# Hybrid HGRN and retention transformer layer for prompt and sample tokens

A Trainium2 kernel in raw Bass, and a series of changes to it. Each change is traced through the code, then its result is given.

The kernel runs one layer on 512 prompt tokens and 8 sample tokens, kept side by side as TT = 520 columns. It normalises the input, runs its weight products section by section (A to H, and V), mixes it through an HGRN and a retention branch, and ends with the FFN and the last gates. SP streams weight tiles into `raw`, ScalarE makes the rounded part `whi`, DVE the remainder `wlo`, and PE multiplies them into the PSUM tensors `acc`, while `lvb`, `ob` and `mb` carry transposes, scores and small sums. At the start PE transposes the raw rows through `lvb` for `xstg` and the normalised rows `xnr` through the five banks of `x_bank`, from which ScalarE and DVE build `xah` and `xal`. All order between engines comes from counted semaphores such as `lv_free`, `misc_full`, `misc_free`, `xa_lo` and `vec_ready`.

## The inputs

The reference program's inputs, by name, type and shape:

~~~text
x_prompt: float32 [1, 512, 1024]
x_sample: float32 [8, 1, 1024]
state_hgrn: float32 [1, 8, 8, 64, 64]
state_ret: float32 [1, 8, 4, 128, 128]
state_conv: float32 [1, 8, 2, 2816]
p_prompt: float32 [1, 1, 512, 256]
p_sample: float32 [1, 8, 1, 256]
lb_logits: float32 [2, 512]
w_in: float32 [1, 1024, 6144]
g_mix: float32 [1, 1024]
g_hg_out: float32 [1, 512]
g_ret_out: float32 [1, 512]
w_br_hg: float32 [1, 512, 1024]
w_br_ret: float32 [1, 512, 1024]
w_out: float32 [1, 1024, 1024]
g_ffn: float32 [1, 1024]
w_up: float32 [1, 1024, 5632]
conv_w: float32 [1, 3, 2816]
conv_b: float32 [1, 2816]
w_down: float32 [1, 2816, 1024]
g_ple: float32 [1, 1024]
w_ple: float32 [1, 256, 1024]
w_ple_gate: float32 [1, 1024, 1024]
g_final: float32 [1024]
~~~

## The kernel

This version passes the check below. Parts that the changes do not touch are left out, as marked.

~~~python
import concourse.bass as bass
from concourse import mybir
from contextlib import ExitStack
NT = 512
NS = 8
TT = NT + NS
HT = TT // 2
DM = 1024
DC = DM // 128
CH = 128
NCH = NT // CH
LV = 7
FF = 2816
FC = FF // 128
PD = 256
EPS = 1e-6
WMAX = FC // 2 * 128
YSPLIT = 384
SEC = dict(A=(0, 0, 2), V=(8, 8, 10), B=(16, 16, 18), C=(32, 32, 34), D=(48, 48, 50), E=(56, 64, 66),
           F=(64, 72, 74), G=(108, 116, 118), H=(124, 132, 126))
SIZE = dict(A=1024, V=1024, B=1024, C=1024, D=1024, E=1024, F=1024, G=WMAX, H=1280)
M_B, M_C, M_F, M_G = 3, 19, 35, 36
L_C, L_F, L_S, L_H, L_Y = 8, 16, 18, 24, 26
MERGES = LV + 1
class Steps:
    def __init__(self, eng, sem, after=None):
        self.eng, self.sem, self.base, self.k, self.it, self.per = eng, sem, 0, 0, 0, 0
        self.after = after
    def loop(self, it, per):
        self.base, self.k, self.it, self.per = self.base + self.k, 0, it, per
    def end(self, rounds):
        assert self.k == self.per, (self.k, self.per)
        self.base, self.k, self.it, self.per = self.base + rounds * self.per, 0, 0, 0
    def __call__(self, ins):
        ins.then_inc(self.sem, 1)
        self.k += 1
        self.eng.wait_ge(self.sem, self.it * self.per + (self.base + self.k))
        if self.after:
            self.after()
def hybrid_layer(nc, x_prompt, x_sample, state_hgrn, state_ret, state_conv, p_prompt, p_sample,
# ... lines 41 to 45 left out
    ALU, ACT = mybir.AluOpType, mybir.ActivationFunctionType
    MUL, ADD, SUB = ALU.mult, ALU.add, ALU.subtract
    KSCALE = float(128 ** -0.5)
    def tiles(w):
        return w[0].rearrange("(c p) (t n) -> p c t n", p=128, n=128)
    win_v, wbh_v, wbr_v, wout_v = tiles(w_in), tiles(w_br_hg), tiles(w_br_ret), tiles(w_out)
    wup_v, wdn_v, wpl_v, wpg_v = tiles(w_up), tiles(w_down), tiles(w_ple), tiles(w_ple_gate)
    COL = {n: i for n, i in zip(("hq", "hf", "hi", "hg", "rq", "rk", "rv", "rg"), range(0, 32, 4))}
    COL.update(ga=32, gb=40)
    xt_dram = nc.dram_tensor("x_transposed", [128, DC, TT], fp).ap()
    vs_dram = nc.dram_tensor("sample_values", [2, NS, 512], fp).ap()
    base = (nc.sbuf_base + 31) // 32 * 32
    def at(name, shape, off, dt=fp):
        size = 4
        for n in shape[1:]:
            size *= n
        assert off + size <= 212832, (name, off + size)
        return nc.alloc_sbuf_tensor_at(name, shape, dt, offset=base + off)
    class Region:
        def __init__(self, start, stop):
            self.at, self.stop = start, stop
        def __call__(self, name, shape, dt=fp):
            size = 4
            for n in shape[1:]:
                size *= n
            t = at(name, shape, self.at, dt)
            self.at += (size + 31) // 32 * 32
            assert self.at <= self.stop, (name, self.at, self.stop)
            return t
    r = Region(0, 33792)
    raw = [r(f"raw{i}", [128, WMAX]) for i in range(2)]
    whi = [r(f"whi{i}", [128, WMAX], fr) for i in range(2)]
    wlo = [r(f"wlo{i}", [128, WMAX], fr) for i in range(2)]
    r = Region(33792, 49152)
    NCST = consts.shape[1]
    CST0 = r.at
    cst = r("cst", [128, NCST])
    msk = r("msk", [128, LV * 64], u32)
    ones128 = r("ones128", [128, 128])
    ones1024 = r("ones1024", [128, 128])
    vc = r("vc", [128, 136])
    lbt = r("lbt", [128, 6, 4])
    eps = r("eps", [128, 1])
    ssx = r("ssx", [128, 8])
    ot = r("ot", [128, 512])
    ident = cst[:, offs["ident"]:offs["ident"] + 128]
    blk64 = cst[:, offs["blk64"]:offs["blk64"] + 128]
    headsel = cst[:, offs["headsel"]:offs["headsel"] + 2]
    cosT = cst[:, offs["cos"]:offs["cos"] + TT]
# ... lines 95 to 103 left out
    XA_END = 82432
# ... lines 105 to 113 left out
    sfull = r("sfull", [128, 8, CH])
    khat = r("khat", [128, 512])
    vhg = r("vhg", [128, NCH, 512])
    v8h = r("v8h", [NS, 512])
    AG0 = r.at
    ghg = r("ghg", [128, 4, TT])
    AR0 = r.at
    kr = r("kr", [128, 4, TT])
    vr = r("vr", [128, NCH, 512])
    v8r = r("v8r", [NS, 512])
    grt = r("grt", [128, 4, TT])
    vst = r("vst", [128, 512])
    tl = [None] + [r(f"tl{i}", [128, 4, CH >> i]) for i in range(1, LV + 1)]
    sbd = r("sbd", [128, 4, 128])
    qz = r("qz", [128, 2, NS])
    sq = r("sq", [128, 512])
    rs = r("rs", [128, 512])
    vb = r("vb", [128, 1024])
    ks8 = r("ks8", [128, 8])
    qs8 = r("qs8", [128, 8])
    sqs = r("sqs", [128, 16])
    rss = r("rss", [128, 16])
    smp = r("smp", [128, 2, NS])
    one = r("one", [128, 1])
    T0 = r.at
    xs = [r(f"xs{i}", [128, TT]) for i in range(2)]
    hiT = r("hiT", [128, TT])
    sg = [r(f"sg{i}", [128, TT]) for i in range(2)]
    r = Region(T0, r.at)
    kst = r("kst", [128, 4, CH])
    qst = r("qst", [128, 4, CH])
    qd = r("qd", [128, 4, CH])
    prb = r("prb", [128, 4, CH])
    r = Region(T0 + 10400, 212832)
    ktk = at("ktk", [128, 512], r.at)
    sgf = r("sgf", [128, TT])
    rst = r("rst", [128, 4, 128])
    ss = at("ss", [128, 8, 64], r.at)
    zq = [at(f"zq{i}", [128, 4, 2, CH // 2], o)
          for i, o in enumerate((T0 + 10400, r.at + 2048, r.at - 2048, T0 + 3 * TT * 4))]
    rsm = r("rsm", [128, 8, 128])
    r = Region(G0, 212832)
    xtok = at("xtok", [128, 5, DM], G1)
    xnr = r("xnr", [128, 5, DM])
    dg = r("dg", [NS, NS])
    vrow = r("vrow", [128, 2, 128])
    xstg = at("xstg", [128, DC, TT], AR0)
    xsm = at("xsm", [128, DC, NS], AR0 + 16640 + 2048)
    gab = at("gab", [128, 2 * DC, TT], G1)
    assert G1 + 16 * TT * 4 <= AG0
    ahh = at("ahh", [128, 4, TT], G0 + 4 * TT * 4, fr)
    ahl = at("ahl", [128, 4, TT], G0, fr)
    arh = at("arh", [128, 4, TT], G0 + 8 * TT * 4, fr)
    arl = at("arl", [128, 4, TT], AG0, fr)
    A0, B0, H0 = 49152, 49152 + 91520, 49152 + 91520 + 33280
    r = Region(A0, B0)
    ach = r("ach", [128, FC, TT], fr)
# ... lines 171 to 197 left out
    tp = r("tp", [128, TT])
    yT = r("yT", [128, DC, TT])
    ytok = r("ytok", [128, 5, DM])
    rt = r("rt", [128, 5])
    ctx = ExitStack()
    with ctx:
        def sem(name):
            return ctx.enter_context(nc.semaphore(name))
        acc = [ctx.enter_context(nc.psum_tensor(f"acc{i}", [128, 2, 512], fp)) for i in range(2)]
        lvb = ctx.enter_context(nc.psum_tensor("lvb", [128, 2, 512], fp))
        ob = ctx.enter_context(nc.psum_tensor("ob", [128, 512], fp))
        mb = ctx.enter_context(nc.psum_tensor("mb", [128, 512], fp))
        raw_loaded = [sem(f"raw_loaded{i}") for i in range(2)]
        hi_ready = sem("hi_ready")
        lo_ready = sem("lo_ready")
        part_done = sem("part_done")
        acc_free = [sem(f"acc_free{i}") for i in range(2)]
        lv_full = sem("lv_full")
        zq_ready = sem("zq_ready")
        sc_full = sem("sc_full")
        merged = sem("merged")
        lv_free = [sem(f"lv_free{i}") for i in range(2)]
        misc_full = sem("misc_full")
        misc_free = sem("misc_free")
        ident_loaded = sem("ident_loaded")
        const_loaded = sem("const_loaded")
        vec_loaded = sem("vec_loaded")
        x_loaded = [sem(f"x_loaded{i}") for i in range(5)]
        set_up = sem("set_up")
        x_sq = sem("x_sq")
        x_root = sem("x_root")
        x_scale = sem("x_scale")
        x_norm = sem("x_norm")
        x_diag = sem("x_diag")
        x_tile = sem("x_tile")
        xa_hi = sem("xa_hi")
        xa_lo = sem("xa_lo")
        vec_ready = sem("vec_ready")
        lb_exp = sem("lb_exp")
        xt_stored = sem("xt_stored")
        sig_ready = sem("sig_ready")
        f_done = sem("f_done")
        swapped = sem("swapped")
        rot_done = sem("rot_done")
        prep = sem("prep")
        o_ready = sem("o_ready")
        v_full = sem("v_full")
        v_taken = sem("v_taken")
        smp_staged = sem("smp_staged")
# ... lines 247 to 295 left out
        def unit(sec, k, it):
            return it * 4 + (SEC[sec][0] + k)
        def parts(sec, k, it, per=4):
            return it * per + (SEC[sec][1] + k)
        def tidx(sec, k, it, per=4):
            return it * (per // 2) + (SEC[sec][2] + k) // 2
        def two(ap):
            return ap.rearrange("p (a b) -> p a b", a=2)
        def ps2(t, lo=0, hi=128):
            return acc[t % 2][lo:hi, :, 0:HT]
        def m4(ap):
            return ap.rearrange("p (a b) -> p a b", a=4)
        def state(h2):
            return sbd[64 * h2:64 * h2 + 64, :, 64 * h2:64 * h2 + 64]
        def x_bank(j):
            return (lvb[:, 0, :], lvb[:, 1, :], ob[:], acc[1][:, 0, :], acc[1][:, 1, :])[j % 5]
        block = ctx.enter_context(nc.Block())
        @block.sync
        def _(sp):
            xp = x_prompt[0].rearrange("(i p) n -> p i n", p=128)
            sp.dma_start(xtok[0:NS, 4, :], x_sample[:, 0, :]).then_inc(x_loaded[4], 16)
            for i in range(NCH):
                sp.dma_start(xtok[:, i, :], xp[:, i, :]).then_inc(x_loaded[i], 16)
            for src, b, row in ((g_mix[0], 0, 8), (lb_logits, 0, 0), (g_ffn[0], 0, 16), (g_ple[0], 0, 24),
                                (g_final, 0, 32), (g_hg_out[0], 0, 40), (g_ret_out[0], 0, 44),
                                (conv_w[0], 1, 0), (conv_b[0], 1, 66)):
                rows = src.rearrange("(c p) -> c p", p=128) if len(src.shape) == 1 \
                    else src.rearrange("i (c p) -> (i c) p", p=128)
                sp.dma_start(vrow[row:row + rows.shape[0], b, :], rows).then_inc(vec_loaded, 16)
            def load(sec, k, it, srcs):
                u = unit(sec, k, it)
                sp.wait_ge(lo_ready, u + 1)
                if len(srcs) == 1:
                    n = (srcs[0].shape[1] + 1) // 2
                    srcs = [srcs[0][:, 0:n], srcs[0][:, n:]]
                at0 = 0
                for src in srcs:
                    n = src.shape[1]
                    dst = raw[k % 2][:, at0 * 128:(at0 + n) * 128].rearrange("p (c n) -> p c n", n=128)
                    sp.dma_start(dst, src).then_inc(raw_loaded[k % 2], 16)
                    at0 += n
# ... lines 337 to 340 left out
            for b in range(2):
                sp.wait_ge(lv_free[b], 4)
            sp.wait_ge(misc_free, 1)
            sp.dma_start(xt_dram, xstg[:]).then_inc(xt_stored, 16)
            with sp.Fori(0, 4) as it:
                for k, n in enumerate(("rq", "rk", "rv", "rg")):
# ... lines 347 to 353 left out
            sp.wait_ge(h_loaded, 16)
            sp.dma_start(ptok[:, 0:NCH, :], p_prompt[0, 0].rearrange("(i p) n -> p i n", p=128)).then_inc(p_loaded, 16)
            sp.dma_start(ptok[0:NS, 4, :], p_sample[0, :, 0, :]).then_inc(p_loaded, 16)
            sp.dma_start(conv_sample[0, :, 0, :], state_conv[0, :, 1, :]).then_inc(stored, 16)
# ... lines 358 to 366 left out
            for it in range(2):
                for k in range(4):
                    load("H", k, it, [wpg_v[:, :, it * 4 + k, :], wpl_v[:, :, it * 4 + k, :]])
                if it == 0:
                    for b in range(2):
                        sp.wait_ge(lv_free[b], L_H // 2)
                    sp.dma_start(conv_prompt[0, 0], csr[0:2, :]).then_inc(stored, 16)
                    sp.dma_start(conv_sample[0, :, 1, :], csr[2:10, :]).then_inc(stored, 16)
# ... lines 375 to 387 left out
        def _(pe):
            def taken():
                pe.sem_inc(pe_passed, 1)
            def level(n):
                return lvb[:, n % 2, :]
            def wait_level(base, k, it, per):
                pe.wait_ge(lv_free[k % 2], it * (per // 2) + (base + k) // 2)
            def wait_misc(base, k, it, per):
                pe.wait_ge(misc_free, it * per + (base + k))
            def product(sec, k, it, slot, tile, chunks, w0, xh, xl, first=True, last=True, tper=4,
                        wait_unit=True, chunk_wait=None, into=None):
                if wait_unit:
                    pe.wait_ge(hi_ready, unit(sec, k, it) + 1)
# ... lines 401 to 419 left out
            pe.wait_ge(x_loaded[4], 16)
            for j in range(DC):
                mm = pe.transpose(mb[:, j * 8:j * 8 + 8], xtok[0:NS, 4, j * 128:(j + 1) * 128],
                                  ident[0:NS, 0:NS])
            mm.then_inc(misc_full, 1)
            def raw_rows(n):
                i = n // 2
                pe.wait_ge(x_loaded[i], 16)
                pe.wait_ge(lv_free[n % 2], n // 2)
                for q in range(4):
                    j = 4 * (n % 2) + q
                    mm = pe.transpose(level(n)[:, q * 128:(q + 1) * 128], xtok[:, i, j * 128:(j + 1) * 128], ident)
                mm.then_inc(lv_full, 1)
            for n in range(4):
                raw_rows(n)
            pe.wait_ge(vec_loaded, 16 * 9)
            pe.wait_ge(misc_free, 1)
            pe.transpose(mb[:, 0:48], vrow[0:48, 0, :], ident[0:48, 0:48])
            pe.transpose(mb[:, 48:136], vrow[0:88, 1, :], ident[0:88, 0:88]).then_inc(misc_full, 1)
            for b in range(2):
                pe.wait_ge(lv_free[b], 2)
            def x_columns(i, j):
                return pe.transpose(x_bank(j)[:, i * 128:(i + 1) * 128], xnr[:, i, j * 128:(j + 1) * 128], ident)
            for i in range(NCH):
                pe.wait_ge(x_norm, i + 1)
                for j in range(5):
                    mm = x_columns(i, j)
                    if i == NCH - 1:
                        mm.then_inc(x_tile, 1)
                if i == 1:
                    pe.wait_ge(x_diag, 1)
                    pe.wait_ge(misc_free, 2)
                    for q in range(DC):
                        mm = pe.matmul(mb[:, q * 8:q * 8 + 8], xtok[0:NS, 4, q * 128:(q + 1) * 128],
                                       dg[0:NS, 0:NS], start=True, stop=True)
                    mm.then_inc(misc_full, 1)
            for j in range(5, DC):
                pe.wait_ge(xa_lo, j - 5 + 2)
                for i in range(NCH):
                    mm = x_columns(i, j)
                mm.then_inc(x_tile, 1)
            pe.sem_inc(v_full, 1)
            def v_transposes():
                for i in range(NCH):
                    mm = pe.transpose(lvb[:, 0, i * 128:(i + 1) * 128], hiT[:, i * 128:(i + 1) * 128], ident)
                mm.then_inc(v_full, 1)
                pe.transpose(lvb[0:NS, 1, 0:128], hiT[:, NT:TT], ident).then_inc(v_full, 1)
            for it in range(2):
                for k in range(4):
                    product("A", k, it, k % 2, k, C8, 0, xah, xal,
                            chunk_wait=(lambda c: pe.wait_ge(xa_lo, c + 2)) if it == 0 and k == 0 else None)
                    if it == 0:
                        raw_rows(k + 4)
            for b in range(2):
                pe.wait_ge(lv_free[b], 4)
            with pe.Fori(0, 2) as it:
                for k in range(4):
# ... lines 477 to 500 left out
            def halves(k, it, between):
                product("B", k, it, k % 2, k, range(4), 0, xah, xal, last=False)
                between()
                product("B", k, it, k % 2, k, range(4, 8), 4, xah, xal, first=False, wait_unit=False)
            with pe.Fori(0, 4) as it:
                def first_scores():
                    pe.wait_ge(v_taken, it * 2 + 9)
                    scores(0, it)
# ... lines 509 to 533 left out
                def head_squares():
                    pe.wait_ge(sq_ready, it + 1)
                    wait_misc(M_B, 2, it, 4)
                    pe.matmul(mb[:], blk64, sq[:], start=True, stop=True).then_inc(misc_full, 1)
                    pe.wait_ge(acc_free[0], tidx("B", 2, it) + 1)
                    v_transposes()
# ... lines 540 to 550 left out
            with pe.Fori(0, 4) as it:
# ... lines 552 to 564 left out
                for b in range(2):
                    pe.wait_ge(lv_free[b], it + L_C // 2 + 1)
                pe.wait_ge(o_free, it + 5)
                pe.wait_ge(staged, it * 2 + 2)
# ... lines 569 to 610 left out
            def mean_square(n):
                pe.wait_ge(p_lo, 3)
                pe.wait_ge(ssq_ready, 8 * (n + 1) + 1)
                for b in range(2):
                    pe.wait_ge(lv_free[b], (L_F, L_H)[n] // 2)
                    pe.matmul(lvb[:, b, 0:HT], ones1024[:], ssq[:, b * HT:(b + 1) * HT],
                              start=True, stop=True).then_inc(lv_full, 1)
            pe.wait_ge(st_loaded, 16)
            wait_misc(M_F, 0, 0, 0)
# ... lines 620 to 630 left out
            def half_sum(k, it):
                if k < 2:
                    pe.wait_ge(ac_lo, FC // (2 - k) + 1)
                product("G", k, it, k % 2, k // 2, range(11 * (k % 2), 11 * (k % 2) + 11), 0, ach, acl,
                        first=k % 2 == 0, last=k % 2 == 1, tper=2)
            def conv_rows(n):
                pe.wait_ge(lv_free[n % 2], L_S // 2 + n // 2)
                for j in range(4 * n, min(4 * n + 4, FC)):
                    mm = pe.transpose(lvb[0:10, n % 2, (j % 4) * 128:(j % 4 + 1) * 128], cs[:, j, :], ident)
                mm.then_inc(lv_full, 1)
# ... lines 641 to 649 left out
            def wait_bank(n):
                pe.wait_ge(lv_free[n % 2], L_Y // 2 + n // 2)
            def y_tile(j, n):
                pe.wait_ge(y_ready, j + 1)
                pe.wait_ge(ys_taken, j // 4)
                pe.transpose(ob[0:NS, (j % 4) * 128:(j % 4 + 1) * 128], yT[:, j, NT:TT], ident)
                wait_bank(n)
                for i in range(NCH):
                    mm = pe.transpose(lvb[:, n % 2, i * 128:(i + 1) * 128], yT[:, j, i * 128:(i + 1) * 128], ident)
                mm.then_inc(lv_full, 1)
            for j in range(DC):
                it, k = j // 4, j % 4
                if j == 0:
                    def wait_tile(c):
                        if c == 6:
                            mean_square(1)
                        pe.wait_ge(xb_lo, 8 + c + 1)
                if j == 1:
                    for b in range(2):
                        pe.wait_ge(lv_free[b], L_Y // 2)
                product("H", k, it, k % 2, 2 * k, C8, 0, xbh, xbl, tper=8,
                        chunk_wait=wait_tile if j == 0 else None, into=lvb if j == 1 else None)
                product("H", k, it, k % 2, 2 * k + 1, range(2), 8, pxh, pxl, tper=8, wait_unit=False)
                if j == 1:
# ... lines 674 to 676 left out
            def token_sums(t, last):
                for i in (0, 4, 1, 2, 3):
                    n = 128 if i < 4 else NS
                    mm = pe.matmul(mb[0:n, i:i + 1], t[:, i * 128:i * 128 + n], ones1024[:, 0:1],
                                   start=not last and i == 0, stop=last and i == 3)
                return mm
# ... lines 683 to 685 left out
            pe.wait_ge(sq_last, 1)
            token_sums(tg, True).then_inc(misc_full, 1)
            y_tile(7, 7)
        @block.scalar
        def _(act):
# ... lines 691 to 693 left out
            def taken():
                act.sem_inc(act_passed, 1)
            def hi(sec, k, it, size=None):
                act.wait_ge(raw_loaded[k % 2], it * 64 + 32 * ((SEC[sec][0] + k) // 2 + 1))
                n = size or SIZE[sec]
                act.activation(whi[k % 2][:, 0:n], raw[k % 2][:, 0:n], ACT.Copy).then_inc(hi_ready, 1)
            def done(sec, k, it, per=4):
                act.wait_ge(part_done, parts(sec, k, it, per) + 1)
            def ahead(sec, k, it, nxt=None):
                if k < 2:
                    hi(sec, k + 2, it)
                elif nxt is None:
                    hi(sec, k - 2, it + 1)
                else:
                    hi(nxt, k - 2, 0)
            act.dma_start(cst[:, 0:offs["cos"]], consts[:, 0:offs["cos"]]).then_inc(ident_loaded, 16)
            act.wait_ge(set_up, 4)
            act.activation(ssx[:, 5:6], eps[:], ACT.Sqrt)
            for q, i in enumerate((4, 0, 1, 2, 3)):
                n = 128 if i < 4 else NS
                act.wait_ge(x_loaded[i], 16)
                act.activation(xnr[0:n, i, :], xtok[0:n, i, :], ACT.Square,
                               accum_out=ssx[0:n, i:i + 1]).then_inc(x_sq, 1)
                act.wait_ge(x_sq, q + 1)
                act.activation(ssx[0:n, i:i + 1], ssx[0:n, i:i + 1], ACT.Sqrt, bias=eps[0:n],
                               scale=1.0 / DM).then_inc(x_root, 1)
            act.dma_start(cst[:, offs["cos"]:], consts[:, offs["cos"]:]).then_inc(const_loaded, 16)
            act.dma_start(msk[:], masks).then_inc(const_loaded, 16)
            hi("A", 0, 0)
            act.wait_ge(misc_free, 3)
            act.activation(xah[:, :, NT:TT], xsm[:], ACT.Copy).then_inc(xa_hi, 1)
            for j in range(DC):
                act.wait_ge(x_tile, j + 1)
                act.activation(xah[:, j, 0:NT], x_bank(j), ACT.Copy,
                               scale=vc[:, 8 + j:9 + j]).then_inc(xa_hi, 1)
            hi("A", 1, 0)
            act.wait_ge(vec_ready, 1)
            act.activation(lbt[:, 1:3, :], lbt[:, 1:3, :], ACT.Exp).then_inc(lb_exp, 1)
            act.sem_inc(v_taken, 1)
            for it in range(2):
                for k in range(4):
                    done("A", k, it)
                    ahead("A", k, it, "V" if it else None)
                    if k % 2 == 0:
                        act.activation(two(sg[k // 2][:]), ps2(0), ACT.Sigmoid).then_inc(sig_ready, 1)
# ... lines 739 to 741 left out
            with act.Fori(0, 2) as it:
                for k in range(4):
# ... lines 744 to 748 left out
                    else:
# ... lines 750 to 752 left out
                        cols = bass.ds(it * 256 + 128 * (k // 2), 128)
                        act.activation(vhg[:, :, cols], m4(lvb[:, 0, :]), ACT.Copy).then_inc(v_taken, 1)
                        act.wait_ge(v_full, it * 4 + (k + 2))
                        taken()
                        act.activation(v8h[:, cols], lvb[0:NS, 1, 0:128], ACT.Copy).then_inc(v_taken, 1)
            def chunk(t, c):
                return t[:, :, bass.ds(c * CH, CH)]
            def branch_hi(t, it, n):
                act.wait_ge(a_done, it + (n + 1))
                taken()
                act.activation(chunk(t, it), m4(ot[:]), ACT.Copy).then_inc(ah_hi, 1)
            def pad_queries(l, it):
                act.wait_ge(prep, it * 8 + (l + 1))
                if l >= 4:
                    act.wait_ge(sc_full, it * LV + (l - 3))
                taken()
                hb = 1 << l
                for p in range(2):
                    rows = slice(64 * p, 64 * p + 64)
                    src = lq[l % 4][rows].rearrange("k c (b two h) -> k c b two h", two=2, h=hb)[:, :, :, 1, :]
                    dst = zq[l % 4][rows, :, p, :].rearrange("k c (b h) -> k c b h", h=hb)
                    ins = act.activation(dst, src, ACT.Copy)
                ins.then_inc(zq_ready, 1)
# ... lines 776 to 780 left out
            def hgrn_chunk(it, last=False):
# ... lines 782 to 789 left out
                for k, scale in ((0, 1.0), (1, KSCALE)):
# ... lines 791 to 796 left out
                    if k == 0:
                        act.wait_ge(vs_stored, 16)
                        for h2 in range(2):
                            v = vs_dram[0, :, bass.ds(it * 128 + 64 * h2, 64)]
                            act.dma_start(vb[64 * h2:64 * h2 + 64, 0:512].rearrange("k (b v) -> k b v", b=NS),
                                          v.unsqueeze(0).broadcast_to([64, NS, 64])).then_inc(vb_loaded, 16)
                        for l in range(4, LV):
                            pad_queries(l, it)
                    else:
                        act.wait_ge(misc_full, it * 4 + (M_B + 1))
                        act.activation(khat[:], mb[:], ACT.Copy).then_inc(misc_free, 1)
                done("B", 2, it)
                ahead("B", 2, it, "C" if last else None)
# ... lines 810 to 815 left out
                act.wait_ge(o_ready, it + 1)
                act.activation(sq[:], ob[:], ACT.Square).then_inc(sq_ready, 1)
                act.wait_ge(misc_full, it * 4 + (M_B + 3))
                act.activation(rs[:], mb[:], ACT.Sqrt, bias=eps[:]).then_inc(misc_free, 1)
                act.wait_ge(v_full, it * 2 + 10)
                taken()
                act.activation(vr[:, :, bass.ds(it * 128, 128)], m4(lvb[:, 0, :]), ACT.Copy).then_inc(v_taken, 1)
                act.wait_ge(v_full, it * 2 + 11)
                taken()
                act.activation(v8r[:, bass.ds(it * 128, 128)], lvb[0:NS, 1, 0:128], ACT.Copy).then_inc(v_taken, 1)
                if not last:
                    for l in range(4):
# ... lines 828 to 896 left out
            def residual(sec, tile, it, per, gain):
                j = it * per + tile
                act.wait_ge(acc_free[tile % 2], tidx(sec, tile, it, per) + 1)
                taken()
                act.activation(xbh[:, j, :], hT[:, j, :], ACT.Copy,
                               scale=vc[:, bass.ds(j + gain, 1)]).then_inc(xb_hi, 1)
            def inverse_rms(n):
                act.wait_ge(lv_full, (L_F, L_H)[n] + 2)
                for b in range(2):
                    act.activation(rstd[:, b * HT:(b + 1) * HT], lvb[:, b, 0:HT], ACT.Sqrt,
                                   bias=eps[:]).then_inc(lv_free[b], 1)
            with act.Fori(0, 2) as it:
                for k in range(4):
# ... lines 910 to 912 left out
            act.wait_ge(misc_full, M_F + 1)
            act.activation(stT[:].rearrange("p a b -> p (a b)"), mb[:, 0:FC * 16], ACT.Copy).then_inc(misc_free, 1)
            inverse_rms(0)
            def ffn(it, nxt=None):
                for k in range(4):
                    done("F", k, it)
                    ahead("F", k, it, nxt)
                    if k % 2 == 0:
# ... lines 921 to 923 left out
                        act.activation(cv[:, 0:NT], ab[k // 2][:, 0:NT], ACT.Identity,
                                       scale=vc[:, bass.ds(it * 2 + (48 + k // 2), 1)],
                                       bias=vc[:, bass.ds(it * 2 + (48 + 3 * FC + k // 2), 1)]).then_inc(c_first, 1)
                        act.wait_ge(c_ready, it * 2 + (k // 2 + 1))
                        act.activation(cv[:], cv[:], ACT.Gelu_apprx_tanh).then_inc(gelu_ready, 1)
# ... lines 929 to 935 left out
            def down(it, nxt=None):
                for k in range(4):
                    done("G", k, it)
                    ahead("G", k, it, nxt)
                    if k % 2:
                        residual("G", k // 2, it, 2, 24)
                    if nxt and k < 3:
                        w = min(512, FF - 2 * k * 512)
                        act.wait_ge(lv_full, L_S + 2 * k + 1)
                        act.activation(csr[:, 2 * k * 512:2 * k * 512 + w], lvb[0:10, 0, 0:w],
                                       ACT.Copy).then_inc(lv_free[0], 1)
            with act.Fori(0, 3) as it:
                down(it)
            down(3, "H")
            inverse_rms(1)
            def y_copy(j, n):
                act.wait_ge(lv_full, L_Y + n + 1)
                act.activation(ytok[:, 0:NCH, j * 128:(j + 1) * 128], m4(lvb[:, 0, :]), ACT.Copy)\
                    .then_inc(lv_free[0], 1)
            for j in range(DC):
                it, k = j // 4, j % 4
# ... lines 957 to 964 left out
                act.wait_ge(h_new, j + 2)
                act.activation(yT[:, j, :], hT[:, j, :], ACT.Copy, scale=vc[:, 32 + j:33 + j]).then_inc(y_ready, 1)
                if j % 2:
                    y_copy(j - 1, j - 1)
            act.wait_ge(misc_full, M_G + 1)
            act.activation(rt[:, 0:4], mb[:, 0:4], ACT.Sqrt, bias=eps[:])
            act.activation(rt[0:NS, 4:5], mb[0:NS, 4:5], ACT.Sqrt, bias=eps[0:NS]).then_inc(misc_free, 1)
            act.wait_ge(rt_ready, 1)
            act.wait_ge(lv_free[1], L_Y // 2 + 3)
            act.wait_ge(ys_taken, 1)
            for i in range(5):
# ... lines 976 to 979 left out
        def _(dve):
            def taken():
                dve.sem_inc(dve_passed, 1)
# ... lines 983 to 986 left out
            def lo(sec, k, it):
                dve.wait_ge(hi_ready, unit(sec, k, it) + 1)
                n = SIZE[sec]
                dve.tensor_tensor(wlo[k % 2][:, 0:n], raw[k % 2][:, 0:n], whi[k % 2][:, 0:n].bitcast(fp),
                                  SUB).then_inc(lo_ready, 1)
            def done(sec, k, it, per=4):
                dve.wait_ge(part_done, parts(sec, k, it, per) + 1)
            def ahead(sec, k, it, nxt=None):
                if k < 2:
                    lo(sec, k + 2, it)
                elif nxt is None:
                    lo(sec, k - 2, it + 1)
                else:
                    lo(nxt, k - 2, 0)
            dve.wait_ge(misc_full, 1)
            dve.tensor_copy(xstg[:, :, NT:TT], mb[:, 0:64].rearrange("p (a b) -> p a b", b=NS)).then_inc(misc_free, 1)
            def x_copy(n):
                dve.wait_ge(lv_full, n + 1)
                h, i = n % 2, n // 2
                dve.tensor_copy(xstg[:, 4 * h:4 * h + 4, i * 128:(i + 1) * 128], m4(lvb[:, h, :])).then_inc(lv_free[h], 1)
            def token_scale(i, q):
                n = 128 if i < 4 else NS
                dve.wait_ge(x_root, q + 1)
                dve.reciprocal(ssx[0:n, i:i + 1], ssx[0:n, i:i + 1]).then_inc(x_scale, 1)
                dve.wait_ge(x_scale, q + 1)
                if i < 4:
                    dve.tensor_scalar(xnr[:, i, :], xtok[:, i, :], ssx[:, i:i + 1], None, MUL).then_inc(x_norm, 1)
            token_scale(4, 0)
            dve.tensor_scalar(dg[0:NS, 0:NS], ident[0:NS, 0:NS], ssx[0:NS, 4:5], None, MUL).then_inc(x_diag, 1)
            x_copy(0)
            token_scale(0, 1)
            x_copy(1)
            x_copy(2)
            token_scale(1, 2)
            x_copy(3)
            token_scale(2, 3)
            token_scale(3, 4)
            dve.wait_ge(misc_full, 2)
            dve.tensor_copy(vc[:], mb[:, 0:136]).then_inc(misc_free, 1)
            dve.wait_ge(misc_free, 2)
            step(dve.tensor_tensor(lbt[:, 0, :], vc[:, 0:4], vc[:, 4:8], ALU.max))
            step(dve.tensor_tensor(lbt[:, 1, :], vc[:, 0:4], lbt[:, 0, :], SUB))
            dve.tensor_tensor(lbt[:, 2, :], vc[:, 4:8], lbt[:, 0, :], SUB).then_inc(vec_ready, 1)
            dve.wait_ge(misc_full, 3)
            dve.tensor_tensor(xsm[:], mb[:, 0:64].rearrange("p (a b) -> p a b", b=NS),
                              vc[:, 8:16].unsqueeze(2).broadcast_to([128, DC, NS]), MUL).then_inc(misc_free, 1)
            lo("A", 0, 0)
            dve.wait_ge(xa_hi, 1)
            dve.tensor_tensor(xal[:, :, NT:TT], xsm[:], xah[:, :, NT:TT].bitcast(fp), SUB).then_inc(xa_lo, 1)
            for j in range(DC):
                dve.wait_ge(xa_hi, j + 2)
                dve.scalar_tensor_tensor(xal[:, j, 0:NT], x_bank(j), vc[:, 8 + j:9 + j],
                                         xah[:, j, 0:NT].bitcast(fp), MUL, SUB).then_inc(xa_lo, 1)
            lo("A", 1, 0)
            dve.wait_ge(lb_exp, 1)
            step(dve.tensor_tensor(lbt[:, 5, :], lbt[:, 1, :], lbt[:, 2, :], ADD))
            step(dve.reciprocal(lbt[:, 5, :], lbt[:, 5, :]))
            step(dve.tensor_tensor(lbt[:, 3, :], lbt[:, 1, :], lbt[:, 5, :], MUL))
            step(dve.tensor_scalar(lbt[:, 4, :], lbt[:, 3, :], -1.0, 1.0, MUL, ADD))
            for it in range(2):
                for k in range(4):
                    done("A", k, it)
                    ahead("A", k, it, "V" if it else None)
                    if it == 0:
                        x_copy(k + 4)
                    j = it * 2 + k // 2
                    if k % 2 == 0:
                        dve.wait_ge(sig_ready, it * 2 + (k // 2 + 1))
                        dve.tensor_tensor(two(qT[:, j, :]), ps2(0), two(sg[k // 2][:]), MUL).then_inc(acc_free[0], 1)
                    else:
                        dve.wait_ge(acc_free[1], tidx("A", k, it) + 1)
                        dve.tensor_scalar(fT[:, j, :], sgf[:], lbt[:, 4, bass.ds(it * 2 + k // 2, 1)],
                                          lbt[:, 3, bass.ds(it * 2 + k // 2, 1)], MUL, ADD).then_inc(f_done, 1)
            with dve.Fori(0, 2) as it:
                for k in range(4):
# ... lines 1062 to 1071 left out
            def merge(use, it):
                for n in (2 * use, 2 * use + 1):
# ... lines 1074 to 1076 left out
                    if n == LV:
                        dve.copy_predicated(
                            sfull[:], ident.bitcast(u32).unsqueeze(1).broadcast_to([128, 8, CH]),
                            lvb[:, 1, 0:8].unsqueeze(2).broadcast_to([128, 8, CH])).then_inc(merged, 1)
                        continue
                    hb = 1 << n
# ... lines 1083 to 1087 left out
            def rotate(dst, k, it):
                step(dve.tensor_tensor(xs[k][:], xs[k][:], sinT, MUL))
                dve.wait_ge(acc_free[k], tidx("B", k, it) + 1)
                dve.tensor_tensor(dst, dst, xs[k][:], ADD).then_inc(rot_done, 1)
            def chunk(t, c):
                return t[:, :, bass.ds(c * CH, CH)]
            def gate_outputs(gate, it, n, per=1):
                step(dve.reciprocal(rs[:], rs[:]))
                dve.wait_ge(ah_lo, it * per + (n + 1))
                dve.tensor_tensor(ot[:], ob[:], rs[:], MUL).then_inc(o_free, 1)
                dve.wait_ge(o_free, it + (n + 2))
                dve.tensor_tensor(m4(ot[:]), m4(ot[:]), chunk(gate, it), MUL).then_inc(a_done, 1)
            def branch_lo(t_lo, t_hi, it, n):
                dve.wait_ge(ah_hi, it + (n + 1))
                dve.tensor_tensor(chunk(t_lo, it), m4(ot[:]), chunk(t_hi, it).bitcast(fp), SUB).then_inc(ah_lo, 1)
            with dve.Fori(0, 4) as it:
                step.loop(it, 6)
# ... lines 1105 to 1132 left out
                for h2 in range(2):
                    mine = slice(64 * h2, 64 * h2 + 64)
                    grown = dve.tensor_tensor(state(h2), state(h2),
                                              mb[mine, 0:256].rearrange("p (c v) -> p c v", c=4), ADD)
                grown.then_inc(misc_free, 1)
                dve.wait_ge(misc_free, it * 4 + (M_B + 3))
                gate_outputs(ghg, it, 0)
                done("B", 3, it)
# ... lines 1141 to 1145 left out
                taken()
                dve.tensor_copy(qT[:, it, NT:TT], mb[:, 0:NS]).then_inc(misc_free, 1)
                branch_lo(ahl, ahh, it, 0)
            step.end(4)
            dve.wait_ge(misc_free, M_C)
            with dve.Fori(0, 4) as it:
                step.loop(it, 4)
                done("C", 0, it)
                dve.wait_ge(lv_full, it * 2 + (L_C + 1))
                dve.tensor_tensor(prb[:].rearrange("s h t -> s (h t)"), lvb[:, 0, :], decay,
                                  MUL).then_inc(lv_free[0], 1)
                dve.wait_ge(lv_full, it * 2 + (L_C + 2))
                dve.tensor_tensor(m4(ktk[:]), m4(lvb[:, 1, :]), kdec.unsqueeze(2).broadcast_to([128, 4, 128]),
# ... lines 1159 to 1213 left out
            def residual(sec, tile, it, per, gain, n):
                j = it * per + tile
                dve.tensor_tensor(two(hT[:, j, :]), ps2(tile), two(hT[:, j, :]), ADD).then_inc(acc_free[tile % 2], 1)
                def low():
                    dve.wait_ge(xb_hi, it * per + (n + tile + 1))
                    dve.scalar_tensor_tensor(xbl[:, j, :], hT[:, j, :], vc[:, bass.ds(j + gain, 1)],
                                             xbh[:, j, :].bitcast(fp), MUL, SUB).then_inc(xb_lo, 1)
                return low
# ... lines 1222 to 1234 left out
            def inverse_rms(n):
                for b in range(2):
                    dve.wait_ge(lv_free[b], (L_F, L_H)[n] // 2 + 1)
                step(dve.reciprocal(rstd[:], rstd[:]))
            dve.wait_ge(misc_free, M_F + 1)
            old = stT[:].rearrange("p j (b w) -> p j b w", w=2)
            def tap(i):
                return vc[:, 48 + FC * i:48 + FC * (i + 1)].unsqueeze(2).broadcast_to([128, FC, NS])
# ... lines 1243 to 1293 left out
            def y_copy(j, n):
                dve.wait_ge(lv_full, L_Y + n + 1)
                dve.tensor_copy(ytok[:, 0:NCH, j * 128:(j + 1) * 128], m4(lvb[:, 1, :])).then_inc(lv_free[1], 1)
# ... lines 1297 to 1332 left out
            def taken():
                pool.sem_inc(pool_passed, 1)
# ... lines 1335 to 1340 left out
            def chunk(t, c):
                return t[:, :, bass.ds(c * CH, CH)]
            def first_level(c):
                step(pool.tensor_tensor(lk[0][:], one[:].unsqueeze(2).broadcast_to([128, 4, CH]), chunk(fT, c), SUB))
                pool.tensor_tensor(lq[0][:], chunk(qT, c), chunk(fT, c), MUL)
                pool.tensor_tensor(qk[:], chunk(qT, c), lk[0][:], MUL).then_inc(prep, 1)
            def next_level(l, c=None):
                hb = 1 << (l - 1)
                def halves(t):
                    return t[:].rearrange("p c (b two h) -> p c b two h", two=2, h=hb)
                q0, q1, k0, k1 = (halves(t[i % 4]) for t in (lq, lk) for i in (l - 1, l))
                t0 = (chunk(fT, c) if l == 1 else tl[l - 1][:]).rearrange("p c (b two) -> p c b two", two=2)
                def pick(t, i):
                    t = t[:, :, :, i, :]
                    return t[:, :, :, 0] if hb == 1 else t.rearrange("p c b h -> p (c b) h")
                def decays(i):
                    if hb == 1:
                        return t0[:, :, :, i]
                    return t0.rearrange("p c b two -> p (c b) two")[:, :, i:i + 1]\
                        .broadcast_to([128, 4 * (CH // (2 * hb)), hb])
# ... lines 1361 to 1365 left out
            def outer(k, w, n):
                pool.wait_ge(vb_loaded, n)
                v = vb[:, 0:NS * w].rearrange("k (b v) -> k b v", b=NS)
                pool.tensor_tensor(v, v, k.unsqueeze(2).broadcast_to([128, NS, w]), MUL).then_inc(outer_ready, 1)
# ... lines 1370 to 1419 left out
            def squares(j, n):
                pool.wait_ge(ssq_ready, j + (n + 1))
                taken()
                step(pool.tensor_tensor(sqt[:], hT[:, j, :], hT[:, j, :], MUL))
                pool.tensor_tensor(ssq[:], ssq[:], sqt[:], ADD).then_inc(ssq_ready, 1)
# ... lines 1425 to 1490 left out
_INS = ["x_prompt", "x_sample", "state_hgrn", "state_ret", "state_conv", "p_prompt", "p_sample", "lb_logits",
        "w_in", "g_mix", "g_hg_out", "g_ret_out", "w_br_hg", "w_br_ret", "w_out", "g_ffn", "w_up", "conv_w",
        "conv_b", "w_down", "g_ple", "w_ple", "w_ple_gate", "g_final"]
_OUTS = [(1, 512, 1024), (8, 1, 1024), (1, 1, 8, 64, 64), (1, 1, 4, 128, 128), (1, 1, 2, 2816),
         (1, 8, 8, 64, 64), (1, 8, 4, 128, 128), (1, 8, 2, 2816)]
def kernel(**inputs):
# ... lines 1497 to 1506 left out
    for name, a in arrays.items():
        args.append(nc.dram_tensor(name, a.shape, _mybir.dt.from_np(a.dtype), kind="ExternalInput").ap())
    for i, shape in enumerate(_OUTS):
        args.append(nc.dram_tensor(f"out_{i}", shape, _mybir.dt.float32, kind="ExternalOutput").ap())
# ... lines 1511 to 1514 left out
~~~

## The check

Each version is built for the chip and then run in the instruction-level simulator with its race detector on. The run must end, and the outputs must be finite and agree with the reference within bounds. A version can fail by a data race (a PSUM bank conflict among them), a semaphore race, a deadlock, NaN or inf, wrong values, a read of memory that it has not written, or a refusal by the build. The simulator fills memory that was never written with NaN and refuses most reads of bytes that still belong to an earlier tile.

## Change 1, to the kernel above

~~~diff
--- before.py
+++ after.py
@@ -1012,7 +1012,7 @@
                 if i < 4:
                     dve.tensor_scalar(xnr[:, i, :], xtok[:, i, :], ssx[:, i:i + 1], None, MUL).then_inc(x_norm, 1)
             token_scale(4, 0)
-            dve.tensor_scalar(dg[0:NS, 0:NS], ident[0:NS, 0:NS], ssx[0:NS, 4:5], None, MUL).then_inc(x_diag, 1)
+            dve.tensor_scalar(dg[0:NS, 0:NS], ident[0:NS, 0:NS], ssx[0:NS, 4:5], float(DM), MUL, MUL).then_inc(x_diag, 1)
             x_copy(0)
             token_scale(0, 1)
             x_copy(1)
~~~

The DVE instruction that builds `dg` now also multiplies by `float(DM)`, so each diagonal entry is `ssx` times 1024. Two things are to be checked: whether the `tensor_scalar` may take `ssx[0:NS, 4:5]` and an immediate as its two scalars, and whether the matmuls of `xtok` with `dg` into `mb`, and the `xsm` made from them, carry the scale that the reference expects.

`ssx[0:NS, 4:5]` is a `[P, 1]` operand and `float(DM)` is an immediate. The Trainium skill's page on VectorE names these two kinds of scalar operand, and its demand for one dtype concerns two `[P, 1]` scalars. The instruction is legal, and entry n of the diagonal becomes 1024 times `ssx` of token n.

ScalarE's `Square` sums a token's squares into `ssx`, its `Sqrt` with `scale=1.0 / DM` turns the sum into the root mean square, and DVE's `reciprocal` inverts it. The division by 1024 is therefore already inside `ssx`. PE forms `xtok` times `dg` in `mb`, and DVE multiplies that by `vc[:, 8:16]` alone to make `xsm`. Prompt columns take `xtok` times `ssx` times the same gains, with no further factor.

Columns `NT:TT` of `xah` and `xal` are thus 1024 times too large. Section A multiplies a projection by its own `ACT.Sigmoid` into `qT`, which is not linear, so no later scaling cancels the factor. The sample tokens' results are wrong.

Verdict: it gives wrong values.

Result: the version gave wrong values.

~~~text
output 0 (1, 512, 1024): relative error 4.446e-06 (under 2e-2 is asked for); farthest at (0, 181, 1016): -0.5413249731063843 for -0.5414537787437439
output 1 (8, 1, 1024): relative error 1.206e+00 (under 2e-2 is asked for); farthest at (2, 0, 504): 1.8549857139587402 for -3.000924825668335
output 2 (1, 1, 8, 64, 64): relative error 3.618e-06 (under 2e-2 is asked for); farthest at (0, 0, 6, 27, 58): -0.6491697430610657 for -0.6491801142692566
output 3 (1, 1, 4, 128, 128): relative error 4.533e-06 (under 2e-2 is asked for); farthest at (0, 0, 3, 99, 37): 3.2875607013702393 for 3.287583351135254
output 4 (1, 1, 2, 2816): relative error 3.576e-06 (under 2e-2 is asked for); farthest at (0, 0, 0, 1114): -0.7763352394104004 for -0.7763501405715942
[cut]
~~~

## Change 2, to the kernel above

~~~diff
--- before.py
+++ after.py
@@ -228,6 +228,7 @@
         x_root = sem("x_root")
         x_scale = sem("x_scale")
         x_norm = sem("x_norm")
+        xs_ready = sem("xs_ready")
         x_diag = sem("x_diag")
         x_tile = sem("x_tile")
         xa_hi = sem("xa_hi")
@@ -308,7 +309,7 @@
         def state(h2):
             return sbd[64 * h2:64 * h2 + 64, :, 64 * h2:64 * h2 + 64]
         def x_bank(j):
-            return (lvb[:, 0, :], lvb[:, 1, :], ob[:], acc[1][:, 0, :], acc[1][:, 1, :])[j % 5]
+            return (ob[:], acc[1][:, 0, :], acc[1][:, 1, :], lvb[:, 0, :], lvb[:, 1, :])[j % 5]
         block = ctx.enter_context(nc.Block())
         @block.sync
         def _(sp):
@@ -432,27 +433,26 @@
                 mm.then_inc(lv_full, 1)
             for n in range(4):
                 raw_rows(n)
-            pe.wait_ge(vec_loaded, 16 * 9)
+            pe.wait_ge(x_diag, 1)
             pe.wait_ge(misc_free, 1)
-            pe.transpose(mb[:, 0:48], vrow[0:48, 0, :], ident[0:48, 0:48])
-            pe.transpose(mb[:, 48:136], vrow[0:88, 1, :], ident[0:88, 0:88]).then_inc(misc_full, 1)
-            for b in range(2):
-                pe.wait_ge(lv_free[b], 2)
+            pe.matmul(mb[:, 0:NS], ones1024[0:NS, :], dg[0:NS, 0:NS], start=True, stop=True).then_inc(misc_full, 1)
+            def vectors():
+                pe.wait_ge(vec_loaded, 16 * 9)
+                pe.wait_ge(misc_free, 2)
+                pe.transpose(mb[:, 0:48], vrow[0:48, 0, :], ident[0:48, 0:48])
+                pe.transpose(mb[:, 48:136], vrow[0:88, 1, :], ident[0:88, 0:88]).then_inc(misc_full, 1)
             def x_columns(i, j):
                 return pe.transpose(x_bank(j)[:, i * 128:(i + 1) * 128], xnr[:, i, j * 128:(j + 1) * 128], ident)
             for i in range(NCH):
+                if i == NCH - 1:
+                    vectors()
                 pe.wait_ge(x_norm, i + 1)
                 for j in range(5):
+                    if i == 0 and j >= 3:
+                        pe.wait_ge(lv_free[j - 3], 2)
                     mm = x_columns(i, j)
                     if i == NCH - 1:
                         mm.then_inc(x_tile, 1)
-                if i == 1:
-                    pe.wait_ge(x_diag, 1)
-                    pe.wait_ge(misc_free, 2)
-                    for q in range(DC):
-                        mm = pe.matmul(mb[:, q * 8:q * 8 + 8], xtok[0:NS, 4, q * 128:(q + 1) * 128],
-                                       dg[0:NS, 0:NS], start=True, stop=True)
-                    mm.then_inc(misc_full, 1)
             for j in range(5, DC):
                 pe.wait_ge(xa_lo, j - 5 + 2)
                 for i in range(NCH):
@@ -720,7 +720,7 @@
             act.dma_start(cst[:, offs["cos"]:], consts[:, offs["cos"]:]).then_inc(const_loaded, 16)
             act.dma_start(msk[:], masks).then_inc(const_loaded, 16)
             hi("A", 0, 0)
-            act.wait_ge(misc_free, 3)
+            act.wait_ge(xs_ready, 1)
             act.activation(xah[:, :, NT:TT], xsm[:], ACT.Copy).then_inc(xa_hi, 1)
             for j in range(DC):
                 act.wait_ge(x_tile, j + 1)
@@ -1012,7 +1012,7 @@
                 if i < 4:
                     dve.tensor_scalar(xnr[:, i, :], xtok[:, i, :], ssx[:, i:i + 1], None, MUL).then_inc(x_norm, 1)
             token_scale(4, 0)
-            dve.tensor_scalar(dg[0:NS, 0:NS], ident[0:NS, 0:NS], ssx[0:NS, 4:5], None, MUL).then_inc(x_diag, 1)
+            dve.tensor_scalar(dg[0:NS, 0:NS], ident[0:NS, 0:NS], ssx[0:NS, 4:5], float(DM), MUL, MUL).then_inc(x_diag, 1)
             x_copy(0)
             token_scale(0, 1)
             x_copy(1)
@@ -1022,14 +1022,13 @@
             token_scale(2, 3)
             token_scale(3, 4)
             dve.wait_ge(misc_full, 2)
+            dve.tensor_tensor(xsm[:], mb[:, 0:NS].unsqueeze(1).broadcast_to([128, DC, NS]), xstg[:, :, NT:TT],
+                              MUL).then_inc(misc_free, 1)
+            dve.wait_ge(misc_full, 3)
             dve.tensor_copy(vc[:], mb[:, 0:136]).then_inc(misc_free, 1)
-            dve.wait_ge(misc_free, 2)
-            step(dve.tensor_tensor(lbt[:, 0, :], vc[:, 0:4], vc[:, 4:8], ALU.max))
-            step(dve.tensor_tensor(lbt[:, 1, :], vc[:, 0:4], lbt[:, 0, :], SUB))
-            dve.tensor_tensor(lbt[:, 2, :], vc[:, 4:8], lbt[:, 0, :], SUB).then_inc(vec_ready, 1)
-            dve.wait_ge(misc_full, 3)
-            dve.tensor_tensor(xsm[:], mb[:, 0:64].rearrange("p (a b) -> p a b", b=NS),
-                              vc[:, 8:16].unsqueeze(2).broadcast_to([128, DC, NS]), MUL).then_inc(misc_free, 1)
+            dve.wait_ge(misc_free, 3)
+            dve.tensor_tensor(xsm[:], xsm[:], vc[:, 8:16].unsqueeze(2).broadcast_to([128, DC, NS]),
+                              MUL).then_inc(xs_ready, 1)
             lo("A", 0, 0)
             dve.wait_ge(xa_hi, 1)
             dve.tensor_tensor(xal[:, :, NT:TT], xsm[:], xah[:, :, NT:TT].bitcast(fp), SUB).then_inc(xa_lo, 1)
~~~

The sample tokens' scale now reaches `xsm` through a matmul of `ones1024` with `dg`, `x_bank` is reordered, and the first three `lbt` instructions are removed. Two things are to be checked: whether `lbt[:, 1:3, :]` is written and `vec_ready` incremented before ScalarE's wait, and whether each `lvb` bank's raw rows are copied out before `x_columns` overwrites them.

ScalarE holds `act.wait_ge(vec_ready, 1)` in front of the `Exp` on `lbt[:, 1:3, :]`. The diff deletes the instruction with `.then_inc(vec_ready, 1)` and adds no increment. That increment was the 1 the wait counts. `vec_ready` stays 0.

The `lvb` halves hold. Raw rows 0 and 2 use the first and 1 and 3 the second, each copy-out adds 1 to its `lv_free`, and columns 3 and 4, the ones now on `lvb`, wait for `lv_free[j - 3]` at 2.

So the start runs on until ScalarE has done `hi("A", 1, 0)` and stops at `vec_ready`. DVE passes `lo("A", 1, 0)` and stops at `dve.wait_ge(lb_exp, 1)`, which only the blocked `Exp` would satisfy. PE needs `hi_ready` 3 for `product` with k = 2, yet only `hi` of k = 0 and 1 were made; the third stands in `ahead` behind the `Exp`. This is a deadlock. The `Exp` would also read `lbt` rows these deleted lines filled, but the wait stops it first.

Verdict: it deadlocks.

Result: the version deadlocked.

~~~text
DeadlockException: Deadlock detected!
simulate(): machine quiescent with 10 timeline(s) still parked — deadlock:
  The program has branches, so an instruction said to be still to come may never run.
  Core 0: ACT is stuck at I-4459 (Activation, kernel.py:731): vec_ready (Sem133) is 0 and must be >= 1. Nothing found on this core adds to it.
  Core 0: SP is stuck at I-7316 (FusedRegOps, just before kernel.py:336): lo_ready (Sem103) is 4 and must be >= 5. DVE I-5620 (TensorTensor, kernel.py:990) would add 1, but comes 5 instructions after I-5610, where DVE is stuck; 49 more instructions would add to it.
[cut]
~~~

## Change 3, to the kernel above

~~~diff
--- before.py
+++ after.py
@@ -228,6 +228,7 @@
         x_root = sem("x_root")
         x_scale = sem("x_scale")
         x_norm = sem("x_norm")
+        xs_ready = sem("xs_ready")
         x_diag = sem("x_diag")
         x_tile = sem("x_tile")
         xa_hi = sem("xa_hi")
@@ -308,7 +309,7 @@
         def state(h2):
             return sbd[64 * h2:64 * h2 + 64, :, 64 * h2:64 * h2 + 64]
         def x_bank(j):
-            return (lvb[:, 0, :], lvb[:, 1, :], ob[:], acc[1][:, 0, :], acc[1][:, 1, :])[j % 5]
+            return (ob[:], acc[1][:, 0, :], acc[1][:, 1, :], lvb[:, 0, :], lvb[:, 1, :])[j % 5]
         block = ctx.enter_context(nc.Block())
         @block.sync
         def _(sp):
@@ -432,27 +433,26 @@
                 mm.then_inc(lv_full, 1)
             for n in range(4):
                 raw_rows(n)
-            pe.wait_ge(vec_loaded, 16 * 9)
+            pe.wait_ge(x_diag, 1)
             pe.wait_ge(misc_free, 1)
-            pe.transpose(mb[:, 0:48], vrow[0:48, 0, :], ident[0:48, 0:48])
-            pe.transpose(mb[:, 48:136], vrow[0:88, 1, :], ident[0:88, 0:88]).then_inc(misc_full, 1)
-            for b in range(2):
-                pe.wait_ge(lv_free[b], 2)
+            pe.matmul(mb[:, 0:NS], ones1024[0:NS, :], dg[0:NS, 0:NS], start=True, stop=True).then_inc(misc_full, 1)
+            def vectors():
+                pe.wait_ge(vec_loaded, 16 * 9)
+                pe.wait_ge(misc_free, 2)
+                pe.transpose(mb[:, 0:48], vrow[0:48, 0, :], ident[0:48, 0:48])
+                pe.transpose(mb[:, 48:136], vrow[0:88, 1, :], ident[0:88, 0:88]).then_inc(misc_full, 1)
             def x_columns(i, j):
                 return pe.transpose(x_bank(j)[:, i * 128:(i + 1) * 128], xnr[:, i, j * 128:(j + 1) * 128], ident)
             for i in range(NCH):
+                if i == NCH - 1:
+                    vectors()
                 pe.wait_ge(x_norm, i + 1)
                 for j in range(5):
+                    if i == 0 and j >= 3:
+                        pe.wait_ge(lv_free[j - 3], 2)
                     mm = x_columns(i, j)
                     if i == NCH - 1:
                         mm.then_inc(x_tile, 1)
-                if i == 1:
-                    pe.wait_ge(x_diag, 1)
-                    pe.wait_ge(misc_free, 2)
-                    for q in range(DC):
-                        mm = pe.matmul(mb[:, q * 8:q * 8 + 8], xtok[0:NS, 4, q * 128:(q + 1) * 128],
-                                       dg[0:NS, 0:NS], start=True, stop=True)
-                    mm.then_inc(misc_full, 1)
             for j in range(5, DC):
                 pe.wait_ge(xa_lo, j - 5 + 2)
                 for i in range(NCH):
@@ -720,7 +720,7 @@
             act.dma_start(cst[:, offs["cos"]:], consts[:, offs["cos"]:]).then_inc(const_loaded, 16)
             act.dma_start(msk[:], masks).then_inc(const_loaded, 16)
             hi("A", 0, 0)
-            act.wait_ge(misc_free, 3)
+            act.wait_ge(xs_ready, 1)
             act.activation(xah[:, :, NT:TT], xsm[:], ACT.Copy).then_inc(xa_hi, 1)
             for j in range(DC):
                 act.wait_ge(x_tile, j + 1)
@@ -1012,7 +1012,7 @@
                 if i < 4:
                     dve.tensor_scalar(xnr[:, i, :], xtok[:, i, :], ssx[:, i:i + 1], None, MUL).then_inc(x_norm, 1)
             token_scale(4, 0)
-            dve.tensor_scalar(dg[0:NS, 0:NS], ident[0:NS, 0:NS], ssx[0:NS, 4:5], None, MUL).then_inc(x_diag, 1)
+            dve.tensor_scalar(dg[0:NS, 0:NS], ident[0:NS, 0:NS], ssx[0:NS, 4:5], float(DM), MUL, MUL).then_inc(x_diag, 1)
             x_copy(0)
             token_scale(0, 1)
             x_copy(1)
@@ -1022,14 +1022,13 @@
             token_scale(2, 3)
             token_scale(3, 4)
             dve.wait_ge(misc_full, 2)
+            dve.tensor_tensor(xsm[:], mb[:, 0:NS].unsqueeze(1).broadcast_to([128, DC, NS]), xstg[:, :, NT:TT],
+                              MUL).then_inc(misc_free, 1)
+            dve.wait_ge(misc_full, 3)
             dve.tensor_copy(vc[:], mb[:, 0:136]).then_inc(misc_free, 1)
-            dve.wait_ge(misc_free, 2)
-            step(dve.tensor_tensor(lbt[:, 0, :], vc[:, 0:4], vc[:, 4:8], ALU.max))
-            step(dve.tensor_tensor(lbt[:, 1, :], vc[:, 0:4], lbt[:, 0, :], SUB))
-            dve.tensor_tensor(lbt[:, 2, :], vc[:, 4:8], lbt[:, 0, :], SUB).then_inc(vec_ready, 1)
-            dve.wait_ge(misc_full, 3)
-            dve.tensor_tensor(xsm[:], mb[:, 0:64].rearrange("p (a b) -> p a b", b=NS),
-                              vc[:, 8:16].unsqueeze(2).broadcast_to([128, DC, NS]), MUL).then_inc(misc_free, 1)
+            dve.wait_ge(misc_free, 3)
+            dve.tensor_tensor(xsm[:], xsm[:], vc[:, 8:16].unsqueeze(2).broadcast_to([128, DC, NS]),
+                              MUL).then_inc(xs_ready, 1)
             lo("A", 0, 0)
             dve.wait_ge(xa_hi, 1)
             dve.tensor_tensor(xal[:, :, NT:TT], xsm[:], xah[:, :, NT:TT].bitcast(fp), SUB).then_inc(xa_lo, 1)
@@ -1037,6 +1036,9 @@
                 dve.wait_ge(xa_hi, j + 2)
                 dve.scalar_tensor_tensor(xal[:, j, 0:NT], x_bank(j), vc[:, 8 + j:9 + j],
                                          xah[:, j, 0:NT].bitcast(fp), MUL, SUB).then_inc(xa_lo, 1)
+            step(dve.tensor_tensor(lbt[:, 0, :], vc[:, 0:4], vc[:, 4:8], ALU.max))
+            step(dve.tensor_tensor(lbt[:, 1, :], vc[:, 0:4], lbt[:, 0, :], SUB))
+            dve.tensor_tensor(lbt[:, 2, :], vc[:, 4:8], lbt[:, 0, :], SUB).then_inc(vec_ready, 1)
             lo("A", 1, 0)
             dve.wait_ge(lb_exp, 1)
             step(dve.tensor_tensor(lbt[:, 5, :], lbt[:, 1, :], lbt[:, 2, :], ADD))
~~~

The sample tokens' scale now reaches `xsm` through a matmul of `ones1024` with `dg`, `x_bank` is reordered, and the first `lbt` instructions move behind the `xal` loop. Two things are to be checked: whether the new order of `misc_full`, `misc_free` and `xs_ready` protects each use of `mb` and `xsm`, and whether `vec_ready` still precedes the `Exp` without a circular wait.

At the start `mb` is used three times. The sample transposes give `misc_full` 1, and DVE's copy to `xstg` gives `misc_free` 1. PE waits for that 1 before the `ones1024` matmul, `misc_full` 2, and DVE's product into `xsm` gives `misc_free` 2. `vectors()` waits for that 2, gives `misc_full` 3, and the copy to `vc` gives `misc_free` 3. Every overwrite of `mb` thus follows the read before it, and the total stays at `M_B` = 3. `inverse_rms` takes the sums that `mean_square` forms with `ones1024` as means, without a scale, so the entries of `ones1024` are 1/1024 and cancel the 1024 in `dg`. Columns 3 and 4, on `lvb`, wait for `lv_free` 2, and columns 5 to 7 reuse the first three banks behind `xa_lo` 2 to 4. The second `xsm` product waits for `misc_free` 3, so the first product and `vc` are complete. ScalarE reads `xsm` behind `xs_ready`, which only that second product raises here, and DVE reads it again behind `xa_hi` 1.

The moved `lbt` instructions follow DVE's wait for `xa_hi` 9, raised by ScalarE's activation of column 7. That activation stands before `act.wait_ge(vec_ready, 1)` in ScalarE's stream, so it needs nothing from `lbt`. The two `step` waits finish rows 0 and 1 before the third instruction raises `vec_ready`. Only afterwards does DVE wait for `hi_ready` 2 and `lb_exp` 1. The chain runs one way, and both places hold.

Verdict: it passes the check.

Result: the version passed the check.
